# A change to a kernel

A Trainium2 kernel in Tile for eight cores. Each change is traced through the code before it is run; then its result is given, and at the end why.

## The inputs

From the reference program:

~~~python
D_MODEL = 1024
BATCH = 1
SEQ = 256
DEPTH = 1
RET_HEADS = 8
RET_QK_DIM = 64
RET_V_DIM = 128
RET_CHUNK = 128
ROPE_BASE = 10000.0
MOBA_HEADS = 8
MOBA_HEAD_DIM = 64
MOBA_BLOCK = 256
MOBA_TOPK = 3
MOBA_Q_CHUNK = 32
REL_BUCKETS = 32
REL_MAX_DIST = 2048
PEER_HEADS = 8
PEER_N_KEYS = 128
PEER_N_EXPERTS = PEER_N_KEYS * PEER_N_KEYS
PEER_QUERY_DIM = 256
PEER_TOPK = 16
PEER_TOKEN_CHUNK = 128
NORM_EPS = 1e-6
NEG_INF = -1e30
RET_QK_W = RET_HEADS * RET_QK_DIM
RET_V_W = RET_HEADS * RET_V_DIM
MOBA_W = MOBA_HEADS * MOBA_HEAD_DIM
IN_SIZES = (RET_QK_W, RET_QK_W, RET_V_W, RET_V_W, MOBA_W, MOBA_W, MOBA_W, D_MODEL, D_MODEL)
IN_WIDTH = sum(IN_SIZES)
kernel_name = "hybrid_retention_moba_peer_layer"
_drawn_inputs = setup_float32
def setup_float32(seed: int = 0) -> dict:
    key = jax.random.key(0)
    ks = jax.random.split(key, 14)
    f32 = jnp.float32
    nrm = lambda k, shape, scale: jax.random.normal(k, shape, f32) * scale
    return {
        "x": nrm(ks[0], (BATCH, SEQ, D_MODEL), 1.0),
        "mix_norm_g": 1.0 + nrm(ks[1], (DEPTH, D_MODEL), 0.1),
        "w_in": nrm(ks[2], (DEPTH, D_MODEL, IN_WIDTH), D_MODEL ** -0.5),
        "ret_w_branch": nrm(ks[3], (DEPTH, RET_V_W, D_MODEL), RET_V_W ** -0.5),
        "moba_q_gain": 1.0 + nrm(ks[4], (DEPTH, MOBA_HEAD_DIM), 0.1),
        "moba_k_gain": 1.0 + nrm(ks[5], (DEPTH, MOBA_HEAD_DIM), 0.1),
        "moba_w_branch": nrm(ks[6], (DEPTH, MOBA_W, D_MODEL), MOBA_W ** -0.5),
        "rel_bias": nrm(ks[7], (REL_BUCKETS, MOBA_HEADS), 0.5),
        "w_out": nrm(ks[8], (DEPTH, D_MODEL, D_MODEL), D_MODEL ** -0.5),
        "ffn_norm_g": 1.0 + nrm(ks[9], (DEPTH, D_MODEL), 0.1),
        "peer_w_q": nrm(ks[10], (DEPTH, D_MODEL, PEER_HEADS * PEER_QUERY_DIM), D_MODEL ** -0.5),
        "peer_sub_keys": nrm(ks[11], (DEPTH, PEER_HEADS, 2, PEER_N_KEYS, PEER_QUERY_DIM // 2), (PEER_QUERY_DIM // 2) ** -0.5),
        "peer_u": nrm(ks[12], (DEPTH, PEER_N_EXPERTS, D_MODEL), D_MODEL ** -0.5),
        "peer_v": nrm(ks[13], (DEPTH, PEER_N_EXPERTS, D_MODEL), D_MODEL ** -0.5),
    }
def setup_float32(seed=0):
    import zlib
    import numpy as np
    out = dict(_drawn_inputs(seed))
    spreads = {}
    factors = {'moba_q_gain': 6.11,
     'moba_k_gain': 5.314,
     'ffn_norm_g': 8.0,
     'peer_w_q': 3.923,
     'peer_sub_keys': 3.931,
     'peer_u': 4.33,
     'peer_v': 3.913}
    for name, (base, spread) in spreads.items():
        noise = np.random.default_rng([zlib.crc32(name.encode()), seed]).standard_normal(out[name].shape)
        drawn = base * np.exp(spread * noise) if base else spread * noise
        out[name] = __import__('jax').numpy.asarray(drawn.astype(out[name].dtype))
    for name, factor in factors.items():
        out[name] = (out[name] * factor).astype(out[name].dtype)
    return out
def setup_inputs():
    return {k: jnp.asarray(v).astype(jnp.bfloat16) for k, v in setup_float32(0).items()}
~~~

## The kernel

This version passes the check below.

~~~python
import math
import numpy as np
import ml_dtypes
import concourse.bass as bass
import concourse.tile as tile
from concourse import mybir
DT = mybir.dt
BF, F16, F32, U32, I32 = DT.bfloat16, DT.float16, DT.float32, DT.uint32, DT.int32
AF = mybir.ActivationFunctionType
OP = mybir.AluOpType
AX = mybir.AxisListType
ALL = ("core_a", "core_b", "hbm")
GROUPS = [list(range(8))]
EPS = 1e-6
NEG = -1e30
def input_shard_spec():
    return {
        "ret_w_branch": (None, None, ALL),
        "moba_w_branch": (None, None, ALL),
        "rel_bias": (None, ALL),
        "w_out": (None, None, ALL),
        "peer_w_q": (None, None, ALL),
        "peer_sub_keys": (None, ALL, None, None, None),
        "peer_u": (None, ALL, None),
        "peer_v": (None, ALL, None),
    }
def _tables():
    bf = ml_dtypes.bfloat16
    half = 32
    inv = np.float32(10000.0) ** (-np.arange(half, dtype=np.float32) / np.float32(half))
    ang = np.arange(256, dtype=np.float32)[:, None] * inv[None, :].astype(np.float32)
    c, s = np.cos(ang), np.sin(ang)
    rope = np.stack([np.concatenate([c, c], 1), np.concatenate([-s, s], 1)], 1)
    rope = rope.reshape(2, 128, 2, 64).transpose(1, 0, 2, 3)
    lg = np.log1p(-np.exp2(-5.0 - np.arange(8, dtype=np.float64)))
    rel = np.arange(256)[None, :] - np.arange(256)[:, None]
    dec = np.where(rel >= 0, np.exp(np.maximum(rel, 0)[None] * lg[:, None, None]), 0.0)
    dec = np.concatenate([dec[:, :128, :], dec[:, 128:, 128:]], 2) / 8
    n = np.arange(256)
    nf = np.maximum(n, 1).astype(np.float32)
    large = 16 + (np.log(nf / np.float32(16)) / np.float32(math.log(2048 / 16)) * np.float32(16)).astype(np.int32)
    bucket = np.where(n < 16, n, np.minimum(large, 31))
    oh = np.zeros((33, 384), np.float32)
    for m in range(384):
        if m <= 255:
            oh[bucket[255 - m], m] = 1
        else:
            oh[32, m] = 1
    eye = np.eye(128, dtype=np.float32)
    return dict(
        rope=np.ascontiguousarray(rope.astype(np.float16)),
        dec=dec.astype(np.float16),
        oh=oh.astype(bf),
        eye32=eye,
        eyes=np.stack([eye, eye[::-1]], 1).astype(bf),
        esel=np.concatenate([np.concatenate([np.zeros((128, 128 * c)), eye, np.zeros((128, 896 - 128 * c))], 1) for c in range(8)], 1).astype(bf),
        io16=np.tile(np.arange(128, dtype=np.float32), (128, 1)).astype(np.float16),
        iof=np.tile(np.arange(16, dtype=np.float32), (128, 1)),
    )
def kernel(tc, ins, outs):
    nc = tc.nc
    out = outs[0]
    tab = {k: nc.inline_tensor(v, name="tab_" + k) for k, v in _tables().items()}
    pid = nc.partition_id()
    ET = mybir.EngineType
    with (
        tc.sbuf_pool(name="big", bufs=1) as big,
        tc.sbuf_pool(name="wk", bufs=2) as wk,
        tc.sbuf_pool(name="ub", bufs=4) as ub,
        tc.psum_pool(name="tp", bufs=2) as tp,
        tc.psum_pool(name="mm", bufs=4) as mm,
        tc.psum_pool(name="pa", bufs=2) as pa,
        tc.tile_pool(name="dr", bufs=1, space=bass.MemoryType.DRAM) as dr,
        tc.manual_schedule(engines={ET.PE, ET.DVE, ET.Activation, ET.SP}),
    ):
        v, a, g, pe = nc.vector, nc.scalar, nc.gpsimd, nc.tensor
        def B(name, shape, dtype, tag=None):
            return big.tile(shape, dtype, name=name, tag=tag or name)
        def MM(name, shape=(128, 512), dtype=F32):
            return mm.tile(list(shape), dtype, name=name, tag="mm")
        def TP(name, shape, dtype):
            return tp.tile(list(shape), dtype, name=name, tag="tp")
        wz = B("wz", [128, 128], BF)
        v.memset(wz[:], 0.0)
        def warm(n):
            pwz = pa.tile([128, 512], F32, name="pwz", tag="pa")
            for _ in range(n):
                pe.matmul(pwz[:, 0:128], wz[:], wz[:], start=True, stop=True)
        warm(24)
        wrm = B("wrm", [128, 2], F32)
        v.memset(wrm[:], 0.0)
        a.activation(wrm[:, 1:2], wrm[:, 0:1], AF.Exp)
        x_sb = B("x_sb", [128, 2, 1024], BF)
        xv = ins["x"][0].rearrange("(a p) d -> p a d", p=128)
        eyes = B("eyes", [128, 2, 128], BF)
        oh = B("oh", [33, 384], BF)
        grow = B("grow", [11, 128], BF)
        v.memset(grow[:], 0.0)
        rb = B("rb", [33, 1], BF)
        v.memset(rb[32:33, :], NEG)
        nc.sync.dma_start(x_sb[:, 0, :], xv[:, 0, :])
        a.dma_start(eyes[:], tab["eyes"][:])
        a.dma_start(grow[0:8, :], ins["mix_norm_g"][0].rearrange("(k p) -> k p", p=128))
        nc.sync.dma_start(x_sb[:, 1, :], xv[:, 1, :])
        g.dma_start(rb[0:32, :], ins["rel_bias"][:])
        a.dma_start(oh[:], tab["oh"][:])
        g.dma_start(grow[8:9, :], ins["ffn_norm_g"][:, bass.ds(pid * 128, 128)])
        g.dma_start(grow[9:10, 0:64], ins["moba_q_gain"][:])
        g.dma_start(grow[10:11, 0:64], ins["moba_k_gain"][:])
        w_in = ins["w_in"][0].rearrange("(k p) n -> p k n", p=128)
        w_sb = B("w_sb", [128, 8, 832], BF, "t16")
        segs = [(3072, 64, 0), (3584, 64, 64), (0, 64, 128), (512, 64, 192), (4096, 64, 256),
                (1024, 128, 320), (2048, 128, 448), (4608, 128, 576), (5632, 128, 704)]
        def load_w(lo, hi):
            for src, wd, dst in segs[lo:hi]:
                nc.sync.dma_start(w_sb[:, :, dst:dst + wd], w_in[:, :, bass.ds(pid * wd + src, wd)])
        load_w(0, 2)
        w16 = B("w16", [1, 384], BF)
        wdram = dr.tile([1, 384], BF, name="wdram")
        hank = B("hank", [128, 256], BF)
        eye32 = B("eye32", [128, 128], F32)
        rope = B("rope", [128, 2, 2, 64], F16)
        dec = B("dec", [128, 384], F16)
        xo = B("xo", [128, 2, 128], BF)
        wr = B("wr", [128, 8, 128], BF)
        wm = B("wm", [128, 4, 128], BF)
        keys = B("keys", [128, 2, 128], BF)
        wq = B("wq", [128, 8, 256], BF)
        wo = B("wo", [128, 8, 128], BF)
        iof = B("iof", [128, 16], F32)
        io16 = B("io16", [128, 128], F16)
        iot = B("iot", [128, 128, 16], F16)
        u_in = ins["peer_u"][0].rearrange("(j p) d -> p j d", p=128)
        u_sb = {}
        v_sb = B("v_sb", [128, 16, 1024], BF)
        v_in = ins["peer_v"][0].rearrange("(j p) d -> p j d", p=128)
        gscr = dr.tile([1, 64], F16, name="gscr")
        ngate = [0]
        def gate(ap):
            n = ngate[0]
            ngate[0] += 1
            nc.sync.dma_start(gscr[0:1, 2 * n:2 * n + 2], ap)
        NQ = 1
        u_q = ins["peer_u"][0].rearrange("(c e j) (q x) -> c q j e x", c=8, j=32, q=4)
        def load_u(c):
            ut = ub.tile([128, 2, 1024], BF, name="u_sb")
            if c < NQ:
                for q in range(4):
                    nc.sync.dma_start(ut[q * 32:(q + 1) * 32].rearrange("p t (e x) -> p (t e) x", e=4), u_q[c, q])
            else:
                nc.sync.dma_start(ut[:], u_in[:, 2 * c:2 * c + 2, :])
            u_sb[c] = ut
        ident, anti = eyes[:, 0, :], eyes[:, 1, :]
        id16 = B("id16", [128, 128], F16)
        g.tensor_copy(id16[:], ident)
        ones32 = B("ones32", [128, 128], F32)
        g.memset(ones32[:], 1.0)
        onesb = B("onesb", [128, 1], BF)
        g.memset(onesb[:], 1.0)
        nhalf = B("nhalf", [128, 4], F32)
        g.memset(nhalf[:], -0.5)
        def prsqrt(ap, add):
            v.tensor_scalar(ap, ap, add, None, OP.add)
            g.tensor_tensor(ap, ap, nhalf[:, 0:2], OP.pow)
        ss = B("ss", [128, 2], F32)
        rstd = B("rstd", [128, 2], F32)
        rsh = B("rsh", [128, 2], F32)
        e2 = B("e2", [128, 2], F32)
        def xsq(t):
            junk = wk.tile([128, 1024], BF, name="junk", bufs=1)
            a.activation(junk[:], x_sb[:, t, :], AF.Square, scale=1.0 / 32, accum_out=ss[:, t:t + 1])
        xsq(0)
        xsq(1)
        g.tensor_scalar(rstd[:], ss[:], EPS, None, OP.add)
        g.tensor_tensor(rstd[:], rstd[:], nhalf[:, 0:2], OP.pow)
        xgs = [B("xg%d" % t, [128, 8, 128], F32, "xg%d" % t) for t in range(2)]
        xh = B("xh", [128, 8, 256], F16, "t4a")
        xl = B("xl", [128, 8, 256], F16, "t4b")
        pts = []
        pg = MM("pg", (128, 16), BF)
        gT = B("gT", [128, 16], F32)
        gT2 = B("gT2", [128, 16], F32)
        pe.transpose(pg[:, 0:8], grow[0:8, :], ident[0:8, 0:8])
        v.tensor_copy(gT[:, 0:8], pg[:, 0:8])
        for t in range(2):
            pt = TP("pt", [128, 8, 128], BF)
            for k in range(8):
                pe.transpose(pt[:, k, :], x_sb[:, t, k * 128:(k + 1) * 128], ident)
            pts.append(pt)
        pw = MM("pw")
        pe.matmul(pw[0:1, 0:384], rb[:], oh[:], start=True, stop=True)
        warm(10)
        for t in range(2):
            v.tensor_tensor(xgs[t][:], pts[t][:], gT[:, 0:8, None].to_broadcast([128, 8, 128]), OP.mult)
            a.copy(xh[:, :, t * 128:(t + 1) * 128], xgs[t][:])
        a.copy(w16[:], pw[0:1, 0:384])
        nc.sync.dma_start(eye32[:], tab["eye32"][:])
        load_w(2, 4)
        nc.sync.dma_start(rope[:], tab["rope"][:])
        load_w(4, 6)
        nc.sync.dma_start(wdram[:], w16[:])
        nc.sync.dma_start(dec[:], tab["dec"][bass.ds(pid, 1)].rearrange("a p n -> p (a n)"))
        load_w(6, 7)
        hs_ = wdram[:]
        nc.sync.dma_start(hank[:], bass.AP(tensor=hs_.tensor, offset=hs_.offset, ap=[[1, 128], [1, 256]]))
        load_w(7, 9)
        nc.sync.dma_start(xo[:], xv[:, :, bass.ds(pid * 128, 128)])
        nc.sync.dma_start(wr[:], ins["ret_w_branch"][0].rearrange("(p k) n -> p k n", k=8))
        nc.sync.dma_start(wm[:], ins["moba_w_branch"][0].rearrange("(p k) n -> p k n", k=4))
        nc.sync.dma_start(keys[:], ins["peer_sub_keys"][0, 0].rearrange("c n d -> n c d"))
        v.tensor_tensor(xl[:, :, 0:128], xgs[0][:], xh[:, :, 0:128], OP.subtract)
        v.tensor_scalar(e2[:], ss[:], EPS, EPS, OP.add, OP.mult)
        v.tensor_scalar(rsh[:], rstd[:], 0.5, None, OP.mult)
        v.tensor_tensor(xl[:, :, 128:256], xgs[1][:], xh[:, :, 128:256], OP.subtract)
        ts_ = [slice(t * 128, (t + 1) * 128) for t in range(2)]
        vv = B("vv", [128, 2, 192], F16)
        qkn = B("qkn", [128, 2, 128], F32)
        hq = [B("hq%d" % t, [128, 2], F32) for t in range(2)]
        rqk = B("rqk", [128, 2, 128], F16)
        psA = [MM("psA%d" % t) for t in range(2)]
        psBq = MM("psBq", (128, 2, 128))
        psBv = MM("psBv", (128, 2, 192))
        psBg = pa.tile([128, 2, 128], F32, name="psBg", tag="pa")
        def amm(t, src, start):
            for k in range(8):
                pe.matmul(psA[t][:, 0:128], src[:, k, ts_[t]], w_sb[:, k, 0:128], start=(start and k == 0), stop=(not start and k == 7))
        def bmm(ps, t, lo, hi):
            for k in range(8):
                pe.matmul(ps[:, t, :], xh[:, k, ts_[t]], w_sb[:, k, lo:hi], start=(k == 0), stop=(k == 7))
        diag = B("diag", [128, 2, 128], F32)
        gk = B("gk", [64, 1], F32)
        amm(0, xh, True)
        bmm(psBq, 0, 128, 256)
        a.activation(rqk[:, 0, :], psBq[:, 0, :], AF.Copy, scale=rstd[:, 0:1])
        amm(1, xh, True)
        pg2 = TP("pg2", (128, 16), BF)
        pe.transpose(pg2[:, 0:11], grow[:], ident[0:11, 0:11])
        v.tensor_copy(gT2[:, 0:11], pg2[:, 0:11])
        v.scalar_tensor_tensor(gk[:], gT2[0:64, 9:10], 0.125, gT2[0:64, 10:11], OP.mult, OP.mult)
        amm(0, xl, False)
        bmm(psBq, 1, 128, 256)
        def sqs(t):
            junk2 = wk.tile([128, 2, 64], F32, name="junk2")
            for c in range(2):
                a.activation(junk2[:, c, :], psA[t][:, c * 64:(c + 1) * 64], AF.Square, scale=0.125, accum_out=hq[t][:, c:c + 1])
        def hqp(t):
            v.tensor_scalar(hq[t][:], hq[t][:], e2[:, t:t + 1], None, OP.add)
            g.tensor_tensor(hq[t][:], hq[t][:], nhalf[:, 0:2], OP.pow)
        def qnorm(t):
            v.tensor_tensor(qkn[:, t, :].rearrange("p (c d) -> p c d", c=2),
                            psA[t][:, 0:128].rearrange("p (c d) -> p c d", c=2),
                            hq[t][:, :, None].to_broadcast([128, 2, 64]), OP.mult)
        m1 = B("m1", [128, 2, 2, 64], F32)
        m2 = B("m2", [128, 2, 2, 64], F32)
        rqk16 = B("rqk16", [128, 2, 2, 64], F16)
        def rotary(t, part):
            r3 = rqk[:, t, :].rearrange("p (c d) -> p c d", c=2)
            if part:
                v.tensor_tensor(rqk16[:, t], m1[:, t], m2[:, t], OP.add)
                return
            v.tensor_tensor(m1[:, t], r3, rope[:, t, 0:1, :].to_broadcast([128, 2, 64]), OP.mult)
            for h in range(2):
                o_, i_ = slice(h * 32, h * 32 + 32), slice(32 - h * 32, 64 - h * 32)
                v.tensor_tensor(m2[:, t, :, o_], r3[:, :, i_], rope[:, t, 1:2, o_].to_broadcast([128, 2, 32]), OP.mult)
        rotary(0, 0)
        sqs(0)
        a.activation(rqk[:, 1, :], psBq[:, 1, :], AF.Copy, scale=rstd[:, 1:2])
        amm(1, xl, False)
        rotary(0, 1)
        hqp(0)
        sqs(1)
        qT = B("qT", [64, 256], F32)
        kT = B("kT", [64, 256], F32)
        rT = B("rT", [64, 2, 256], F16)
        prt = TP("prt", [128, 2, 256], F16)
        pq = TP("pqk", [128, 2, 256], F32)
        def qkT(t):
            for c in range(2):
                pe.transpose(pq[0:64, c, ts_[t]], qkn[:, t, c * 64:(c + 1) * 64], eye32[:])
            a.copy(qT[:, ts_[t]], pq[0:64, 0, ts_[t]])
            v.tensor_scalar(kT[:, ts_[t]], pq[0:64, 1, ts_[t]], gk[:], None, OP.mult)
        def rtT(t):
            for c in range(2):
                pe.transpose(prt[0:64, c, ts_[t]], rqk16[:, t, c, :], id16[:])
            a.copy(rT[:, :, ts_[t]], prt[0:64, :, ts_[t]])
        rtT(0)
        bmm(psBv, 0, 256, 448)
        rotary(1, 0)
        hqp(1)
        qnorm(0)
        rotary(1, 1)
        qkT(0)
        rtT(1)
        qnorm(1)
        a.activation(vv[:, 0, :], psBv[:, 0, :], AF.Copy, scale=rstd[:, 0:1])
        qkT(1)
        psr = pa.tile([128, 512], F32, name="psr", tag="pa")
        rs16 = B("rs16", [128, 384], F16)
        pe.matmul(psr[:, 0:256], rT[:, 1, 0:128], rT[:, 0, :], start=True, stop=True)
        pe.matmul(psr[:, 256:384], rT[:, 1, 128:256], rT[:, 0, 128:256], start=True, stop=True)
        psS = [MM("psS%d" % t) for t in range(2)]
        def logits(t):
            n = 128 * (t + 1)
            pe.matmul(psS[t][:, 0:n], qT[:, t * 128:(t + 1) * 128], kT[:, 0:n], start=True, stop=False)
            pe.matmul(psS[t][:, 0:n], anti, hank[:, 256 - n:256], start=False, stop=True)
        nms = [wk.tile([128, 1], F32, name="nm") for _ in range(2)]
        zs = [wk.tile([128, 1], F32, name="z") for _ in range(2)]
        p32s = [wk.tile([128, 256], F32, name="p32") for _ in range(2)]
        p16s = [wk.tile([128, 256], F16, name="p16") for _ in range(2)]
        def smax(t):
            v.tensor_reduce(nms[t][:], psS[t][:, 0:128 * (t + 1)], AX.X, OP.max, negate=True)
        def sexp(t):
            n = 128 * (t + 1)
            a.activation(p32s[t][:, 0:n], psS[t][:, 0:n], AF.Exp, bias=nms[t][:], accum_out=zs[t][:])
        def snorm(t):
            n = 128 * (t + 1)
            v.reciprocal(zs[t][:], zs[t][:])
            v.tensor_scalar(p16s[t][:, 0:n], p32s[t][:, 0:n], zs[t][:], None, OP.mult)
        v.tensor_tensor(rs16[:], psr[:, 0:384], dec[:], OP.mult)
        logits(0)
        smax(0)
        sexp(0)
        logits(1)
        bmm(psBv, 1, 256, 448)
        a.activation(vv[:, 1, :], psBv[:, 1, :], AF.Copy, scale=rstd[:, 1:2])
        smax(1)
        sexp(1)
        snorm(0)
        pso = psr[:, 0:256].rearrange("p (t c) -> p t c", t=2)
        pe.matmul(pso[:, 0, :], rs16[:, 0:128], vv[:, 0, 64:192], start=True, stop=True)
        pe.matmul(pso[:, 1, :], rs16[:, 128:256], vv[:, 0, 64:192], start=True, stop=False)
        pe.matmul(pso[:, 1, :], rs16[:, 256:384], vv[:, 1, 64:192], start=False, stop=True)
        bmm(psBg, 0, 448, 576)
        bmm(psBg, 1, 448, 576)
        psG = [MM("psG%d" % c) for c in range(2)]
        def gates(c):
            for k in range(8):
                pe.matmul(psG[c][:, 0:256], w_sb[:, k, 576 + c * 128:704 + c * 128], xh[:, k, :], start=(k == 0), stop=(k == 7))
        gates(0)
        gates(1)
        mvar = B("mvar", [128, 2, 2], F32)
        for t in range(2):
            st = wk.tile([128, 6], F32, name="st")
            v.bn_stats(st[:], pso[:, t, :])
            v.bn_aggr(mvar[:, t, :], st[:])
        prsqrt(mvar[:, :, 1], EPS)
        snorm(1)
        th = B("th", [128, 2, 128], F32)
        s1 = B("s1", [128, 2, 128], F32)
        for t in range(2):
            a.activation(th[:, t, :], psBg[:, t, :], AF.Tanh, scale=rsh[:, t:t + 1])
        for t in range(2):
            a.activation(diag[:, t, :], eye32[:], AF.Copy, scale=rstd[:, t:t + 1])
        pT = B("pT", [128, 3, 128], F16)
        ptp = TP("ptp", [128, 3, 128], F16)
        for t in range(2):
            for j in range(t + 1):
                pe.transpose(ptp[:, t + j, :], p16s[t][:, j * 128:(j + 1) * 128], id16[:])
        v.tensor_copy(pT[:], ptp[:])
        po = MM("po")
        pe.matmul(po[0:64, 0:128], vv[:, 0, 0:64], pT[:, 0, :], start=True, stop=True)
        pe.matmul(po[0:64, 128:256], vv[:, 0, 0:64], pT[:, 1, :], start=True, stop=False)
        pe.matmul(po[0:64, 128:256], vv[:, 1, 0:64], pT[:, 2, :], start=False, stop=True)
        atT = B("atT", [64, 256], F16)
        a.copy(atT[:], po[0:64, 0:256])
        for t in range(2):
            v.scalar_tensor_tensor(s1[:, t, :], th[:, t, :], 1.0, psBg[:, t, :], OP.add, OP.mult)
        prb = TP("prb", [128, 256], F32)
        for t in range(2):
            pe.matmul(prb[:, t * 128:(t + 1) * 128], ones32[:], diag[:, t, :], start=True, stop=True)
        rbc = B("rbc", [128, 256], F32)
        a.copy(rbc[:], prb[:])
        grT = B("grT", [128, 256], F16)
        pgr = TP("pgr", [128, 2, 128], F16)
        gr = B("gr", [128, 2, 128], F16)
        on = B("on", [128, 2, 128], F32)
        for t in range(2):
            v.scalar_tensor_tensor(on[:, t, :], pso[:, t, :], mvar[:, t, 0:1], s1[:, t, :], OP.subtract, OP.mult)
        for t in range(2):
            v.tensor_scalar(gr[:, t, :], on[:, t, :], mvar[:, t, 1:2], rsh[:, t:t + 1], OP.mult, OP.mult)
            pe.transpose(pgr[:, t, :], gr[:, t, :], id16[:])
        v.tensor_copy(grT[:], pgr[:].rearrange("p a b -> p (a b)"))
        gate(grT[0:1, 0:2])
        nc.sync.dma_start(wq[:], ins["peer_w_q"][0].rearrange("(k p) n -> p k n", p=128))
        nc.sync.dma_start(wo[:], ins["w_out"][0].rearrange("(p k) n -> p k n", k=8))
        nc.sync.dma_start(io16[:], tab["io16"][:])
        nc.sync.dma_start(iof[:], tab["iof"][:])
        warm(20)
        gath_r = B("gath_r", [128, 8, 256], F16, "t4c")
        gath_a = B("gath_a", [128, 4, 256], F16, "t4d")
        with tc.collective(replica_groups=GROUPS, shared_outs=[gath_a[:], gath_r[:]], sems=2, stream="e1") as cc:
            cc.remote_dma_broadcast_einops(gath_a[:], atT[:], remote_sem=cc.sems[0], repeat="R (m k) f -> S (R m) k f", sizes=dict(k=4))
            cc.remote_dma_broadcast_einops(gath_r[:], grT[:], remote_sem=cc.sems[1], repeat="R (m k) f -> S (R m) k f", sizes=dict(k=8))
            cc.wait_inc(cc.sems[0], 16, acquire=[gath_a[:]])
            cc.wait_inc(cc.sems[1], 16, acquire=[gath_r[:]])
        tg = B("tg", [128, 2, 256], F32)
        for c in range(2):
            v.tensor_tensor(tg[:, c, :], psG[c][:, 0:256], rbc[:], OP.mult)
            a.activation(tg[:, c, :], tg[:, c, :], AF.Tanh, scale=0.5)
        xoT = B("xoT", [128, 256], F32)
        xog = B("xog", [128, 256], F32)
        gho = B("gho", [128, 1], F32)
        pxo = TP("pxo", [128, 256], BF)
        for t in range(2):
            pe.transpose(pxo[:, t * 128:(t + 1) * 128], xo[:, t, :], ident)
        a.copy(xoT[:], pxo[:])
        a.activation(xog[:], pxo[:], AF.Copy, scale=gT2[:, 8:9])
        a.activation(wrm[:, 1:2], wrm[:, 0:1], AF.Gelu)
        v.tensor_scalar(gho[:], gT2[:, 8:9], 0.5, None, OP.mult)
        uT = B("uT", [128, 4, 2048], F32)
        uTb = uT[:].bitcast(BF).rearrange("p q (e s) -> p q s e", s=2)
        def utrans(j, eng):
            ptu = TP("ptu", [128, 4, 128], F32)
            for q in range(4):
                pe.transpose(ptu[:, q, :], u_sb[j // 2][:, j % 2, :].bitcast(F32).rearrange("p (m y) -> p y m", y=4)[:, q], eye32[:])
            (v.tensor_copy if eng is v else a.copy)(uT[:, :, j * 128:(j + 1) * 128], ptu[:])
        def utq(j):
            v.transpose(uT[:, :, j * 128:(j + 1) * 128].rearrange("p b (e j) -> p e b j", e=4),
                        u_sb[j // 2][:, j % 2, :].bitcast(F32).rearrange("p (e i b) -> p e b i", e=4, b=4))
        keysT = B("keysT", [128, 2, 128], BF)
        wqT = B("wqT", [128, 2, 1024], BF)
        wqk = B("wqk", [128, 8, 256], F16)
        ptk = TP("ptk", [128, 2, 128], BF)
        for c in range(2):
            pe.transpose(ptk[:, c, :], keys[:, c, :], ident)
        v.tensor_copy(keysT[:], ptk[:])
        psy, psz = MM("psy"), MM("psz")
        for r in range(4):
            pe.matmul(psz[:, 0:256], wm[:, r, :], gath_a[:, r, :], start=(r == 0), stop=(r == 3))
        for r in range(8):
            pe.matmul(psy[:, 0:256], wr[:, r, :], gath_r[:, r, :], start=(r == 0), stop=(r == 7))
        mb_ = B("mb_", [128, 256], F32)
        ma_ = B("ma_", [128, 256], F32)
        m16 = B("m16", [128, 256], F16)
        v.scalar_tensor_tensor(mb_[:], tg[:, 1, :], 1.0, psz[:, 0:256], OP.add, OP.mult)
        v.scalar_tensor_tensor(ma_[:], tg[:, 0, :], 1.0, psy[:, 0:256], OP.add, OP.mult)
        v.tensor_tensor(m16[:], ma_[:], mb_[:], OP.add)
        gath_m = B("gath_m", [128, 8, 256], F16, "t4a")
        with tc.collective(replica_groups=GROUPS, shared_outs=[gath_m[:]], sems=1, stream="e2") as cc:
            cc.remote_dma_broadcast_einops(gath_m[:], m16[:], remote_sem=cc.sems[0], repeat="R (m k) f -> S (R m) k f", sizes=dict(k=8))
            cc.wait_inc(cc.sems[0], 16, acquire=[gath_m[:]])
        gate(m16[0:1, 0:2])
        load_u(0)
        for c in range(2):
            ptq = TP("ptq", [128, 8, 128], BF)
            for k in range(8):
                pe.transpose(ptq[:, k, :], wq[:, k, c * 128:(c + 1) * 128], ident)
            (v.tensor_copy if c else a.copy)(wqT[:, c, :], ptq[:].rearrange("p k d -> p (k d)"))
        warm(12)
        px = MM("px")
        for r in range(8):
            pe.matmul(px[:, 0:256], wo[:, r, :], gath_m[:, r, :], start=(r == 0), stop=(r == 7))
        warm(16)
        x2 = B("x2", [128, 256], F32)
        x2h = B("x2h", [128, 256], F16)
        sq = B("sq", [128, 256], BF)
        pay = B("pay", [128, 256], F16)
        pss_ = B("pss_", [128, 2], F32)
        v.scalar_tensor_tensor(pay[:], px[:, 0:256], gho[:], xog[:], OP.mult, OP.add)
        v.scalar_tensor_tensor(x2[:], px[:, 0:256], 0.5, xoT[:], OP.mult, OP.add)
        a.activation(sq[:], x2[:], AF.Square, scale=1.0 / 32)
        pss2 = MM("pss2", (128, 2))
        for t in range(2):
            pe.matmul(pss2[:, t:t + 1], sq[:, t * 128:(t + 1) * 128], onesb[:], start=True, stop=True)
        v.tensor_scalar(pss_[:], pss2[:], EPS / 8, None, OP.add)
        gx = B("gx", [128, 8, 256], F16, "t4b")
        gxf = gx[:]
        gss = B("gss", [128, 8, 2], F32)
        with tc.collective(replica_groups=GROUPS, shared_outs=[gx[:], gss[:]], sems=2, stream="e2b") as cc:
            cc.remote_dma_broadcast_einops(gx[:], pay[:], remote_sem=cc.sems[0], repeat="R (k x) f -> S (R k) x f", sizes=dict(x=8))
            cc.remote_dma_broadcast_einops(gss[:], pss_[:], remote_sem=cc.sems[1], repeat="R p f -> S p R f")
            cc.wait_inc(cc.sems[0], 16, acquire=[gx[:]])
            cc.wait_inc(cc.sems[1], 16, acquire=[gss[:]])
        for k2 in range(4):
            ps = MM("pwk", (128, 2, 256))
            for kk in range(2):
                for c in range(2):
                    k = k2 * 2 + kk
                    pe.matmul(ps[:, kk, c * 128:(c + 1) * 128], wqT[:, c, :].rearrange("p (m x) -> p x m", x=8)[:, k], keysT[:, c, :],
                              start=True, stop=True)
            a.copy(wqk[:, k2 * 2:k2 * 2 + 2, :], ps[:])
        gate(pss_[0:1, 0:1].bitcast(F16))
        for c in range(1, 8):
            load_u(c)
        esel = B("esel", [128, 1024], BF)
        nc.sync.dma_start(esel[:], tab["esel"][:, bass.ds(pid * 1024, 1024)])
        a.copy(x2h[:], x2[:])
        for j in range(2):
            utq(j)
        warm(14)
        r2 = B("r2", [128, 2], F32)
        v.tensor_reduce(r2[:], gss[:].rearrange("p r t -> p t r"), AX.X, OP.add)
        g.tensor_tensor(r2[:], r2[:], nhalf[:, 0:2], OP.pow)
        psc = [pa.tile([128, 512], F32, name="psc%d" % t, tag="pa") for t in range(2)]
        def scores(t):
            for k in range(8):
                pe.matmul(psc[t][:, 0:256], gxf[:, k, t * 128:(t + 1) * 128], wqk[:, k, :], start=(k == 0), stop=(k == 7))
        scores(0)
        warm(12)
        diag2 = B("diag2", [128, 2, 128], F32, "diag")
        for t in range(2):
            v.tensor_scalar(diag2[:, t, :], eye32[:], r2[:, t:t + 1], None, OP.mult)
        prb2 = TP("prb2", [128, 256], F32)
        for t in range(2):
            pe.matmul(prb2[:, t * 128:(t + 1) * 128], ones32[:], diag2[:, t, :], start=True, stop=True)
        r2bc = B("r2bc", [128, 256], F16)
        a.copy(r2bc[:], prb2[:])
        h2 = B("h2", [128, 8, 256], F16, "t4c")
        scores(1)
        utrans(2, a)
        idxT = [B("idxT%d" % t, [16, 8, 3, 16], F16) for t in range(2)]
        idx = [B("idx%d" % t, [128, 3, 16], F16) for t in range(2)]
        tk = [dict() for _ in range(2)]
        def topk_a(t):
            ps = psc[t]
            top = wk.tile([128, 2, 16], F32, name="top")
            tix = wk.tile([128, 2, 16], U32, name="tix")
            tif = wk.tile([128, 2, 16], F32, name="tif")
            srs = [wk.tile([128, 128], F32, name="sr%d" % c) for c in range(2)]
            sc = [ps[:, c * 128:(c + 1) * 128] for c in range(2)]
            for c in range(2):
                v.max(top[:, c, 0:8], sc[c])
            for c in range(2):
                v.match_replace(srs[c][:], top[:, c, 0:8], sc[c], -3e38)
            for c in range(2):
                v.max(top[:, c, 8:16], srs[c][:])
            if t == 0:
                for k in range(0, 8, 2):
                    v.tensor_tensor(h2[:, k:k + 2, :], gxf[:, k:k + 2, :], r2bc[:, None, :].to_broadcast([128, 2, 256]), OP.mult)
            cand = wk.tile([128, 16, 16], F32, name="cand")
            v.tensor_tensor(cand[:], top[:, 0, :, None].to_broadcast([128, 16, 16]),
                            top[:, 1, None, :].to_broadcast([128, 16, 16]), OP.add)
            for c in range(2):
                v.max_index(tix[:, c, 0:8], top[:, c, 0:8], sc[c])
                v.max_index(tix[:, c, 8:16], top[:, c, 8:16], srs[c][:])
            v.tensor_copy(tif[:], tix[:])
            tk[t].update(tif=tif, cand=cand)
        def topk_m(t):
            cand = tk[t]["cand"]
            cf = cand[:].rearrange("p a b -> p (a b)")
            cr = wk.tile([128, 256], F32, name="cr")
            fin = wk.tile([128, 16], F32, name="fin")
            pos = wk.tile([128, 16], U32, name="pos")
            dlt = wk.tile([128, 16], F32, name="dlt")
            th2 = wk.tile([128, 16], F32, name="th2")
            rsc = wk.tile([128, 1], F32, name="rsc")
            v.max(fin[:, 0:8], cf)
            v.tensor_scalar(rsc[:], r2[:, t:t + 1], 0.5, None, OP.mult)
            v.match_replace(cr[:], fin[:, 0:8], cf, -3e38)
            v.max_index(pos[:, 0:8], fin[:, 0:8], cf)
            v.max(fin[:, 8:16], cr[:])
            v.tensor_scalar(dlt[:], fin[:], fin[:, 0:1], None, OP.subtract)
            v.max_index(pos[:, 8:16], fin[:, 8:16], cr[:])
            tk[t].update(pos=pos, th2=th2, dlt=dlt, rsc=rsc)
        def topk_b(t):
            tif, pos, th2 = (tk[t][n] for n in ("tif", "pos", "th2"))
            pk = wk.tile([128, 3, 16], F32, name="pk")
            ab = wk.tile([128, 2, 16], U32, name="ab")
            abf = wk.tile([128, 2, 16], F32, name="abf")
            z = wk.tile([128, 1], F32, name="z2")
            ex = wk.tile([128, 16], F32, name="ex")
            eq = [wk.tile([128, 16, 16], F32, name="eq") for _ in range(2)]
            v.tensor_scalar(ab[:, 0, :], pos[:], 4, None, OP.logical_shift_right)
            v.tensor_scalar(ab[:, 1, :], pos[:], 15, None, OP.bitwise_and)
            v.tensor_scalar(ex[:], th2[:], -1.0, 1.0, OP.mult, OP.add)
            v.tensor_copy(abf[:], ab[:])
            v.reciprocal(ex[:], ex[:])
            for c in range(2):
                v.tensor_tensor(eq[c][:], abf[:, c, :, None].to_broadcast([128, 16, 16]),
                                iof[:, None, :].to_broadcast([128, 16, 16]), OP.is_equal)
            v.scalar_tensor_tensor(ex[:], th2[:], 1.0, ex[:], OP.add, OP.mult, accum_out=z[:])
            for c in range(2):
                v.tensor_tensor(eq[c][:], eq[c][:], tif[:, c, None, :].to_broadcast([128, 16, 16]), OP.mult)
            v.reciprocal(z[:], z[:])
            v.tensor_reduce(pk[:, 0, :], eq[0][:], AX.X, OP.add)
            v.tensor_scalar(pk[:, 2, :], ex[:], z[:], None, OP.mult)
            v.tensor_reduce(pk[:, 1, :], eq[1][:], AX.X, OP.add)
            tk[t]["pk"] = pk
        def topk_t(t):
            a.activation(tk[t]["th2"][:], tk[t]["dlt"][:], AF.Tanh, scale=tk[t]["rsc"][:])
        def topk_c(t):
            pti = TP("pti", (128, 512), F32)
            for q in range(3):
                pe.transpose(pti[0:16, q * 128:(q + 1) * 128], tk[t]["pk"][:, q, :], eye32[:])
            a.copy(idxT[t][:].rearrange("k s q t -> k q s t"),
                   pti[0:16, 0:384].rearrange("k (q s t) -> k q s t", q=3, s=8))
            with tc.collective(replica_groups=GROUPS, shared_outs=[idx[t][:].rearrange("p q t -> p (q t)")], sems=1, stream="e3%d" % t) as cc:
                cc.remote_dma_broadcast_einops(idx[t][:].rearrange("p q t -> p (q t)"), idxT[t][:].rearrange("k s q t -> k (s q t)"),
                                               remote_sem=cc.sems[0], rearrange="R k (S f) -> S (R k) f")
                cc.wait_inc(cc.sems[0], 16, acquire=[idx[t][:].rearrange("p q t -> p (q t)")])
        AT = B("AT", [128, 16, 256], F16, "t16")
        def uphase(j0, j1):
            for j in range(j0, j1):
                ps = MM("psu")
                for k in range(8):
                    pe.matmul(ps[:, 0:256], uTb[:, k // 2, k % 2, j * 128:(j + 1) * 128], h2[:, k, :], start=(k == 0), stop=(k == 7))
                a.activation(AT[:, j, :], ps[:, 0:256], AF.Gelu)
        P1 = [B("P1%d" % t, [128, 128, 16], F16, "xg%d" % t) for t in range(2)]
        P2 = [B("P2%d" % t, [128, 128, 16], F16, ("x_sb", "wqT")[t]) for t in range(2)]
        gs = [B("gs%d" % t, [128, 8, 16, 16], F16, ("t4d", "t4a")[t]) for t in range(2)]
        grx = [B("grx%d" % t, [128, 8, 16, 16], F16, ("wq", "grx1")[t]) for t in range(2)]
        HT = [B("HT%d" % t, [128, 16, 128], F16, ("t4b", "t4d")[t]) for t in range(2)]
        def onehot(t, q):
            sl = slice(q * 8, q * 8 + 8)
            ib = [idx[t][:, n, None, sl].to_broadcast([128, 128, 8]) for n in range(3)]
            v.tensor_tensor(P1[t][:, :, sl], iot[:, :, sl], ib[0], OP.is_equal)
            v.tensor_tensor(P2[t][:, :, sl], iot[:, :, sl], ib[1], OP.is_equal)
            v.tensor_tensor(P1[t][:, :, sl], P1[t][:, :, sl], ib[2], OP.mult)
        def gphase(t, q):
            gv = gs[t][:].rearrange("p c j t -> p t (c j)")
            ps = MM("psg", (128, 4, 128))
            for i in range(4):
                pe.matmul(ps[:, i, :], P2[t][:, :, q * 4 + i], P1[t][:, :, q * 4 + i], start=True, stop=True)
            a.copy(gv[:, q * 4:q * 4 + 4, :], ps[:])
        def exch4(t):
            o_, i_ = [q[t][:].rearrange("p c j t -> p c (j t)") for q in (grx, gs)]
            with tc.collective(replica_groups=GROUPS, shared_outs=[o_], sems=1, stream="e4%d" % t) as cc:
                cc.remote_dma_broadcast_einops(o_, i_, remote_sem=cc.sems[0], rearrange="R p S f -> S p R f")
                cc.wait_inc(cc.sems[0], 16, acquire=[o_])
        def hphase(t, j0=0, j1=16):
            for j in range(j0, j1, 4):
                v.tensor_tensor(HT[t][:, j:j + 4, :].rearrange("p j (r t) -> p j r t", r=8),
                                AT[:, j:j + 4, t * 128:(t + 1) * 128].rearrange("p j (r t) -> p j r t", r=8),
                                grx[t][:, :, j:j + 4, :].rearrange("p r j t -> p j r t"), OP.mult)
        accs = {}
        pieces = {(t, h): (h * 512, 512, 0) for t in range(2) for h in range(2)}
        pieces[1, 1] = (512, 384, 0)
        pieces[1, 2] = (896, 128, 1)
        def vmm(t, h, j0, j1):
            lo, w, _ = pieces[t, h]
            if j0 == 0:
                accs[t, h] = pa.tile([128, 512], F32, name="ac", tag="pa")
                pe.matmul(accs[t, h][:, 0:w], x2h[:, t * 128:(t + 1) * 128], esel[:, lo:lo + w], start=True, stop=False)
            for j in range(j0, j1):
                pe.matmul(accs[t, h][:, 0:w], HT[t][:, j, :], v_sb[:, j, lo:lo + w], start=False, stop=(j == 15))
        def vout(t, h):
            lo, w, direct = pieces[t, h]
            part = wk.tile([128, 512], BF, name="part")
            a.copy(part[:, 0:w], accs[t, h][:, 0:w])
            if direct:
                ri = B("rid", [128, 8, w], BF, "wr")[:]
            else:
                ri = wk.tile([128, 512], BF, name="ri")[:, 0:w].rearrange("p (r c) -> p r c", r=8)
            with tc.collective(replica_groups=GROUPS, shared_outs=[ri], sems=1, stream="e5%d%d" % (t, h)) as cc:
                if direct:
                    cc.remote_dma_broadcast_einops(ri, part[:, 0:w], remote_sem=cc.sems[0], repeat="R p c -> S p R c")
                else:
                    cc.remote_dma_broadcast_einops(ri, part[:, 0:w], remote_sem=cc.sems[0], rearrange="R p (S c) -> S p R c")
                cc.wait_inc(cc.sems[0], 16, acquire=[ri])
            accs[t, h] = ri
        def tail(t, h):
            lo, w, direct = pieces[t, h]
            ri = accs[t, h]
            c = w if direct else w // 8
            ps = MM("prd", (128, c))
            for r in range(8):
                pe.matmul(ps[:], ident, ri[:, r, :], start=(r == 0), stop=(r == 7))
            red = wk.tile([128, 128], BF, name="red")
            v.tensor_copy(red[:, 0:c], ps[:])
            if direct:
                nc.sync.dma_start(out[0, t * 128:(t + 1) * 128, lo:lo + w], red[:, 0:c])
                return
            fo = wk.tile([128, 512], BF, name="fo")[:, 0:w].rearrange("p (r c) -> p r c", r=8)
            with tc.collective(replica_groups=GROUPS, shared_outs=[fo], sems=1, stream="e6%d%d" % (t, h)) as cc:
                cc.remote_dma_broadcast_einops(fo, red[:, 0:c], remote_sem=cc.sems[0], repeat="R p c -> S p R c")
                cc.wait_inc(cc.sems[0], 16, acquire=[fo])
            nc.sync.dma_start(out[0, t * 128:(t + 1) * 128, lo:lo + w], fo.rearrange("p r c -> p (r c)"))
        topk_a(0)
        topk_m(0)
        def uu(j):
            uphase(j, j + 1)
            if j + 3 < 16:
                utrans(j + 3, a)
            if j < 4:
                a.copy(iot[:, j * 32:(j + 1) * 32, :], io16[:, j * 32:(j + 1) * 32, None].to_broadcast([128, 32, 16]))
        def load_v(c):
            nc.sync.dma_start(v_sb[:, 2 * c:2 * c + 2, :], v_in[:, 2 * c:2 * c + 2, :])
        load_v(0)
        load_v(1)
        uu(0)
        uu(1)
        topk_t(0)
        topk_b(0)
        uu(2)
        uu(3)
        topk_c(0)
        gate(idx[0][0:1, 0, 0:2])
        for c in range(2, 5):
            load_v(c)
        topk_a(1)
        for j in range(4, 8):
            uu(j)
        for q in range(2):
            onehot(0, q)
        gphase(0, 0)
        gphase(0, 1)
        topk_m(1)
        uu(8)
        uu(9)
        topk_t(1)
        gphase(0, 2)
        gphase(0, 3)
        exch4(0)
        gate(gs[0][0:1, 7, 15, 14:16])
        load_v(5)
        topk_b(1)
        for j in range(10, 14):
            uu(j)
        topk_c(1)
        gate(idxT[1][0:1, 7, 2, 0:2])
        load_v(6)
        load_v(7)
        hphase(0, 0, 12)
        uu(14)
        uu(15)
        onehot(1, 0)
        hphase(0, 12, 16)
        onehot(1, 1)
        vmm(0, 0, 0, 16)
        vout(0, 0)
        for q in range(4):
            gphase(1, q)
        exch4(1)
        vmm(0, 1, 0, 16)
        vout(0, 1)
        hphase(1)
        tail(0, 0)
        vmm(1, 0, 0, 16)
        vout(1, 0)
        tail(0, 1)
        vmm(1, 1, 0, 16)
        vout(1, 1)
        tail(1, 0)
        vmm(1, 2, 0, 16)
        vout(1, 2)
        tail(1, 1)
        tail(1, 2)
~~~

## The check

Each version is built for the chip and then run in the instruction-level simulator with its race detector on. The run must end, and the outputs must be finite and agree with the reference within bounds. A version can fail by a data race, a semaphore race, a deadlock, NaN or inf, wrong values, a read of memory that it has not written, or a refusal by the build. The simulator fills memory that was never written with NaN and refuses most reads of bytes that still belong to an earlier tile. Tile gives a tile its slot at its first write; tiles of one tag take their slots in the order in which the code first writes them, while other ready work may be reordered; a deadlock over slots is found when the kernel is built.

## Change 1, to the kernel above

~~~diff
--- before.py
+++ after.py
@@ -273,12 +273,14 @@
         kT = B("kT", [64, 256], F32)
         rT = B("rT", [64, 2, 256], F16)
         prt = TP("prt", [128, 2, 256], F16)
-        pq = TP("pqk", [128, 2, 256], F32)
-        def qkT(t):
-            for c in range(2):
-                pe.transpose(pq[0:64, c, ts_[t]], qkn[:, t, c * 64:(c + 1) * 64], eye32[:])
-            a.copy(qT[:, ts_[t]], pq[0:64, 0, ts_[t]])
-            v.tensor_scalar(kT[:, ts_[t]], pq[0:64, 1, ts_[t]], gk[:], None, OP.mult)
+        pq = [TP("pqk0", [128, 256], F32), MM("pqk1", (128, 256))]
+        def qkT(t, part):
+            if part == 0:
+                for c in range(2):
+                    pe.transpose(pq[c][0:64, ts_[t]], qkn[:, t, c * 64:(c + 1) * 64], eye32[:])
+                a.copy(qT[:, ts_[t]], pq[0][0:64, ts_[t]])
+            else:
+                v.tensor_scalar(kT[:, ts_[t]], pq[1][0:64, ts_[t]], gk[:], None, OP.mult)
         def rtT(t):
             for c in range(2):
                 pe.transpose(prt[0:64, c, ts_[t]], rqk16[:, t, c, :], id16[:])
@@ -289,15 +291,20 @@
         hqp(1)
         qnorm(0)
         rotary(1, 1)
-        qkT(0)
+        warm(4)
+        qkT(0, 0)
         rtT(1)
+        a.activation(vv[:, 0, :], psBv[:, 0, :], AF.Copy, scale=rstd[:, 0:1])
+        bmm(psBv, 1, 256, 448)
         qnorm(1)
-        a.activation(vv[:, 0, :], psBv[:, 0, :], AF.Copy, scale=rstd[:, 0:1])
-        qkT(1)
+        qkT(0, 1)
+        qkT(1, 0)
+        qkT(1, 1)
         psr = pa.tile([128, 512], F32, name="psr", tag="pa")
         rs16 = B("rs16", [128, 384], F16)
         pe.matmul(psr[:, 0:256], rT[:, 1, 0:128], rT[:, 0, :], start=True, stop=True)
         pe.matmul(psr[:, 256:384], rT[:, 1, 128:256], rT[:, 0, 128:256], start=True, stop=True)
+        a.activation(vv[:, 1, :], psBv[:, 1, :], AF.Copy, scale=rstd[:, 1:2])
         psS = [MM("psS%d" % t) for t in range(2)]
         def logits(t):
             n = 128 * (t + 1)
@@ -316,16 +323,13 @@
             n = 128 * (t + 1)
             v.reciprocal(zs[t][:], zs[t][:])
             v.tensor_scalar(p16s[t][:, 0:n], p32s[t][:, 0:n], zs[t][:], None, OP.mult)
+        logits(0)
         v.tensor_tensor(rs16[:], psr[:, 0:384], dec[:], OP.mult)
-        logits(0)
         smax(0)
         sexp(0)
         logits(1)
-        bmm(psBv, 1, 256, 448)
-        a.activation(vv[:, 1, :], psBv[:, 1, :], AF.Copy, scale=rstd[:, 1:2])
         smax(1)
         sexp(1)
-        snorm(0)
         pso = psr[:, 0:256].rearrange("p (t c) -> p t c", t=2)
         pe.matmul(pso[:, 0, :], rs16[:, 0:128], vv[:, 0, 64:192], start=True, stop=True)
         pe.matmul(pso[:, 1, :], rs16[:, 128:256], vv[:, 0, 64:192], start=True, stop=False)
@@ -336,15 +340,15 @@
         def gates(c):
             for k in range(8):
                 pe.matmul(psG[c][:, 0:256], w_sb[:, k, 576 + c * 128:704 + c * 128], xh[:, k, :], start=(k == 0), stop=(k == 7))
-        gates(0)
-        gates(1)
         mvar = B("mvar", [128, 2, 2], F32)
         for t in range(2):
             st = wk.tile([128, 6], F32, name="st")
             v.bn_stats(st[:], pso[:, t, :])
             v.bn_aggr(mvar[:, t, :], st[:])
         prsqrt(mvar[:, :, 1], EPS)
+        snorm(0)
         snorm(1)
+        warm(10)
         th = B("th", [128, 2, 128], F32)
         s1 = B("s1", [128, 2, 128], F32)
         for t in range(2):
@@ -365,6 +369,7 @@
         a.copy(atT[:], po[0:64, 0:256])
         for t in range(2):
             v.scalar_tensor_tensor(s1[:, t, :], th[:, t, :], 1.0, psBg[:, t, :], OP.add, OP.mult)
+        gates(0)
         prb = TP("prb", [128, 256], F32)
         for t in range(2):
             pe.matmul(prb[:, t * 128:(t + 1) * 128], ones32[:], diag[:, t, :], start=True, stop=True)
@@ -385,7 +390,7 @@
         nc.sync.dma_start(wo[:], ins["w_out"][0].rearrange("(p k) n -> p k n", k=8))
         nc.sync.dma_start(io16[:], tab["io16"][:])
         nc.sync.dma_start(iof[:], tab["iof"][:])
-        warm(20)
+        gates(1)
         gath_r = B("gath_r", [128, 8, 256], F16, "t4c")
         gath_a = B("gath_a", [128, 4, 256], F16, "t4d")
         with tc.collective(replica_groups=GROUPS, shared_outs=[gath_a[:], gath_r[:]], sems=2, stream="e1") as cc:
~~~

### Trace

1. The diff, in order.
   - Hunk 1 splits `pq`: `pqk0` [128,256] F32 under tag "tp", `pqk1` under tag "mm". `qkT` gains `part`.
   - Hunk 2 adds `warm(4)` (a `pwz` tile, tag "pa"). It moves `vv[:, 0, :]` and `bmm(psBv, 1, 256, 448)` ahead of `qnorm(1)`, orders the `qkT` parts, and places `vv[:, 1, :]` after the `psr` matmuls.
   - Hunk 3 puts `logits(0)` ahead of `rs16`, and removes the old `bmm(psBv, 1, ...)`, `vv[:, 1, :]` and `snorm(0)`.
   - Hunk 4 removes `gates(0)` and `gates(1)`, puts `snorm(0)` after `prsqrt`, and adds `warm(10)` after `snorm(1)`.
   - Hunk 5 adds `gates(0)` before `prb`.
   - Hunk 6 replaces `warm(20)` by `gates(1)`.

2. Hunk 1, tag "mm" with `bufs=4`. First writes run `pg`, `pw`, `psA0`, `psBq`, `psA1`, `psBv`, `pqk1`. `psA1` takes the bank of `pg`, which is free after `v.tensor_copy(gT[:, 0:8], pg[:, 0:8])`. `psBv` takes the bank of `pw`, free after `a.copy(w16[:], ...)`. Does `pqk1` find a bank? The last reader of `psBq` is `a.activation(rqk[:, 1, :], psBq[:, 1, :], ...)`, which the code writes before `rtT(0)`. `psA0` is also finished with `qnorm(0)`. A bank is free by work that stands earlier, so this closes.

3. Hunk 1, tag "tp" with `bufs=2`. `prt` and `pqk0` are live together. The predecessors `pts[0]`, `pts[1]` and `pg2` have their last reads in the `xgs` multiplies and in the `gT2` copy, all earlier. `ptp` follows later, after `rtT(1)` copies `prt` out and `qkT(1, 0)` copies `pqk0` out. That makes two live at most, and closes.

4. Operands of the split. The transposes write `pq[c][0:64, ts_[t]]`, 64 partitions by 128 fp32 columns, from `qkn[:, t, c * 64:(c + 1) * 64]` against fp32 `eye32`. `qT` reads `pq[0]` and `kT` reads `pq[1]`, the same q and k halves as before. For t=0, `qkT(0, 0)` fills columns 0:128 of both tiles. `qkT(0, 1)` then reads `pq[1]` columns 0:128, and `qkT(1, 0)` and `qkT(1, 1)` handle 128:256. Every byte that `logits` reads in `qT` and `kT` is written first.

5. Hunk 2, `bmm(psBv, 1, ...)`. Could its start flag damage `psBv[:, 0, :]`? The Trainium skill's PSUM page says a first matmul clears written-bits of the whole bank in the quadrants it writes, not data. Group t=0 has already finished with k=7, and `psBv[:, 0, :]` is read into `vv[:, 0, :]` before group t=1 starts. `vv[:, 1, :]` is written before the `pso` matmuls read it. No damage.

6. Hunk 3. `logits(0)` writes `psS0`. The banks of `psA0` and `psA1` are free after `qnorm(0)` and `qnorm(1)`. The `rs16` multiply reads `psr` before the `pso` matmuls overwrite columns 0:256 of it. `snorm(0)` still precedes the `ptp` transposes that read `p16s[0]`. Nothing is read early.

7. Tag "pa" with `bufs=2`, traced through its tiles up to hunk 4's `warm(10)`. `warm` makes a new one per call: `pwz = pa.tile([128, 512], F32, name="pwz", tag="pa")`. The early calls `warm(24)`, `warm(10)` and the new `warm(4)` hold banks only until their own matmuls end, since nothing reads `pwz`. Then `psr` is first written by the `rT` matmuls and takes one bank. `psBg` is first written by `bmm(psBg, 0, 448, 576)` and takes the other. Both lines stand before hunk 4's `warm(10)`.

8. Is either bank given up before the new `warm(10)`? `pso` is a view of `psr`, and its last readers are `v.scalar_tensor_tensor(on[:, t, :], pso[:, t, :], mvar..., s1[:, t, :], ...)`, well below the new line. `psBg` is read by `a.activation(th[:, t, :], psBg[:, t, :], AF.Tanh, ...)` and by `v.scalar_tensor_tensor(s1[:, t, :], th[:, t, :], 1.0, psBg[:, t, :], ...)`, both below it too. So at that point both slots are held, and `pwz` has to wait for the second `s1` instruction (or for `on`, which itself needs `s1`).

9. Can `s1` run while the tensor engine waits at `warm(10)`? The schedule is fixed by `tc.manual_schedule(engines={ET.PE, ET.DVE, ET.Activation, ET.SP})`. The `th` activations only need `psBg` and `rsh`, so ScalarE proceeds. On VectorE the order after `snorm(1)` is `v.tensor_copy(pT[:], ptp[:])`, then the two `s1` instructions. The copy needs `pe.transpose(ptp[:, t + j, :], ...)`, three transposes that come after `warm(10)` in the tensor engine's order.

10. The ring is therefore closed: `warm(10)` needs a "pa" bank; the bank needs `s1`; `s1` stands behind the `pT` copy on VectorE; that copy needs the `ptp` transposes; those stand behind `warm(10)` on the tensor engine. The replaced `warm(20)` had no such ring, because it stood after `s1`, `on` and the `grT` copy had already consumed both banks. No loop count or timing alters this.

11. Remaining places. For `gates(0)` after `po`, the "mm" banks of `psS0`, `psS1`, `psBv` and `pqk1` are all finished by earlier reads, so `po`, `psG0` and `psG1` fit. `psz` and `psy` take the remaining bank and `po`'s after the `atT` copy. `tg` reads `psG[c]` after both `gates` calls. `w_sb` and `xh` are still intact there, since `AT` (tag "t16") and `gath_m` (tag "t4a") are written later. No second fault appears.

12. Weighing: the data flow of the moved pieces holds, and the "mm" and "tp" counts fit. The third "pa" tile requested while `psr` and `psBg` are both live is a cycle present on every run of the written order, and a slot cycle is met when the kernel is built. The forecast is a deadlock over the "pa" slots at `warm(10)`.

Verdict before the run: it deadlocks (chance of passing: 4 in 100).

### Result

The version deadlocked.

~~~text
concourse.bass_interp.DeadlockException: Deadlock detected!
Tile gath_m_581 (needed by I-583, InstRemoteDMABroadcastHostgenTriggerAnt from kernel.py::444) is waiting for a slot of tag 't4a' of pool 'big' (bufs=1); all of that tag's slots are held by xh_209.
Tile pwz_461 (needed by I-462, InstMatmult from kernel.py::88) is waiting for a slot of tag 'pa' of pool 'pa' (bufs=2); all of that tag's slots are held by psBg_281, psr_403.
If the tiles on a line above must be live at the same time, raise bufs= for their tag or give some of them another tag.
Core 0, ins I-463, InstMatmult from kernel.py::88 deadlocked waiting for instruction I-462, InstMatmult from kernel.py::88 to start in instruction I-463
Core 0, ins I-464, InstMatmult from kernel.py::88 deadlocked waiting for instruction I-463, InstMatmult from kernel.py::88 to start in instruction I-464
Core 0, ins I-480, InstMatmult from kernel.py::362 deadlocked waiting for instruction I-471, InstMatmult from kernel.py::88
~~~

## Trying a fix

Step 10 found this ring: pwz_461, wanted by I-462 at kernel.py::88, finds both pa slots held by psBg_281 and psr_403. gath_m_581, waiting for xh_209, is a consequence. The added warm(10) needs a bank outside pa; an mm bank keeps its place.

~~~diff
--- before.py
+++ after.py
@@ -83,6 +83,6 @@
         wz = B("wz", [128, 128], BF)
         v.memset(wz[:], 0.0)
-        def warm(n):
-            pwz = pa.tile([128, 512], F32, name="pwz", tag="pa")
+        def warm(n, pool=pa, tag="pa"):
+            pwz = pool.tile([128, 512], F32, name="pwz", tag=tag)
             for _ in range(n):
                 pe.matmul(pwz[:, 0:128], wz[:], wz[:], start=True, stop=True)
@@ -349,5 +349,5 @@
         snorm(0)
         snorm(1)
-        warm(10)
+        warm(10, mm, "mm")
         th = B("th", [128, 2, 128], F32)
         s1 = B("s1", [128, 2, 128], F32)
~~~

At warm(10) the four mm banks hold psBv, pqk1, psS0 and psS1, all last read by work written earlier, so pwz gets one without s1. po, psG0 and psG1 follow in the other banks; psz and psy reuse those of pwz and po. No pool grows. The remaining risk is a fault hidden behind the ring, such as the later xh reads in gates(1) before gath_m; the tensor engine reaches those without e2, so none is expected. Chance of passing: 91 in 100.

The patched version passed the check.

The patched version passes, so moving the filler's tile to "mm" ends the wait; it was not run on a chip. The patch cures the fault for the check: `warm(10)` keeps its place and its matmuls, no order is written in beyond the slot waits of "mm", and no part of the change is given up. The run does not show which bank `pwz` takes, so the forecast's list of banks stays a reading of the code. The code shows no other `warm` call in such a ring.

## Why change 1 failed

The rule that decides the case is that a tile needs a free slot of its tag at its first write, and it comes from the statement of the check. A filler whose result nobody reads still needs such a slot.

Before the change no `warm` call stood between the first write of `psBg` and the last reads of `psr` and `psBg`, so the two "pa" slots sufficed. `gates(0)` and `gates(1)`, the last readers of `xh`, stood above that span's end and behind no such wait.

On a chip. The build stops while the instructions are being ordered, so no program exists and nothing reaches a chip.

The trace in hindsight. Step 10 has one slip: it counts the `grT` copy among the readers that freed the two "pa" banks, but that copy reads `pgr`, a "tp" tile, and only `s1` and `on` end the use of `psBg` and `psr`. Steps 7 to 9 and the ring that step 10 closes decided it, and these hold. The patched version keeps every other part of the change and passes. That bears out, for the simulator and only together, that the moved `bmm(psBv, 1, 256, 448)` of step 5 and the delayed `gates` of step 11 are sound. The "mm" and "tp" counts of steps 2 and 3 fit as well, with one more "mm" tile than the trace counted.

To carry over. When a filler call such as `warm` is added under a manual schedule, count the tiles of its tag that are live at that line, and check whether their last readers depend on work that the same engine issues after the call.
